# A change to a kernel

A Trainium2 kernel in raw Bass. Each change is traced through the code before it is run; then its result is given, and at the end why.

## The inputs

From the reference program:

~~~python
D_MODEL = 1024
BATCH = 1
SEQ = 256
DEPTH = 2
GRID_W = 64
CTX_LEN = 256
HEAD_DIM = 64
N_SLOTS = D_MODEL // HEAD_DIM
CONV_CH = D_MODEL // 2
CONV_W = 3
NA_HEADS = N_SLOTS // 2
NA_ROWS = 8
NA_COLS = 16
SWA_HEADS = N_SLOTS // 2
SWA_KV_HEADS = max(1, SWA_HEADS // 4)
SWA_WINDOW = 128
BLOCK = 128
DIFF_HEADS = N_SLOTS // 4
D_FF = 256 * math.ceil(8 * D_MODEL / 3 / 256)
N_EXPERTS = 8
TOP_K = 2
D_FF_EXPERT = D_FF // 2
ROPE_THETA = 10000.0
EPS = 1e-6
NEG = -1e30
N_EVEN = (DEPTH + 1) // 2
N_ODD = DEPTH // 2
NA_W = NA_HEADS * HEAD_DIM
EV_Q = 3 * CONV_CH + NA_W
EV_KV = 2 * NA_W
EV_OUT = CONV_CH + NA_W
C_Q = SWA_HEADS * HEAD_DIM
C_KV = SWA_KV_HEADS * HEAD_DIM
D_QK = DIFF_HEADS * 2 * HEAD_DIM
D_V = DIFF_HEADS * 2 * HEAD_DIM
OD_Q = C_Q + D_QK
OD_KV = 2 * C_KV + D_QK + D_V
OD_OUT = C_Q + D_V
NORM_EPS = 1e-6
D_FF_2 = 2816
CONV_CH_2 = 1024
CONV_WIDTH = 31
SSM_D_INNER = 1024
SSM_HEAD_DIM = 64
SSM_HEADS = SSM_D_INNER // SSM_HEAD_DIM
SSM_GROUPS = 2
def setup_inputs(seed=0):
    out = dict(first_inputs(seed))
    for name, value in second_inputs(seed + 1).items():
        if name != "x":
            out[name + "_2"] = value
    return out
def setup_inputs(seed=0):
    import zlib
    import numpy as np
    out = dict(_drawn_inputs(seed))
    spreads = {}
    factors = {'ev_q_g': 8.0,
     'ev_k_g': 8.0,
     'ev_rpb': 8.0,
     'od_cq_g': 8.0,
     'od_ck_g': 8.0,
     'od_sink': 8.0,
     'od_dq_g': 6.592,
     'od_dk_g': 3.808,
     'od_lam_q1': 2.892,
     'od_lam_k2': 4.086,
     'od_subln_g': 3.364,
     'conv_dw_b_2': 2.708,
     'conv_ln_b_2': 5.211,
     'ssm_conv_b_2': 3.173}
    for name, (base, spread) in spreads.items():
        noise = np.random.default_rng([zlib.crc32(name.encode()), seed]).standard_normal(out[name].shape)
        drawn = base * np.exp(spread * noise) if base else spread * noise
        out[name] = jnp.asarray(drawn.astype(out[name].dtype))
    for name, factor in factors.items():
        out[name] = (out[name] * factor).astype(out[name].dtype)
    return out
~~~

## The kernel

This version passes the check below. Parts that the changes do not touch are left out, as marked.

~~~python
from contextlib import ExitStack
import concourse.bass as bass
from concourse import mybir
import numpy as np
F32 = mybir.dt.float32
F32R = mybir.dt.float32r
ACT = mybir.ActivationFunctionType
ALU = mybir.AluOpType
AX = mybir.AxisListType
P = 128
TOK = 256
NT = TOK // P
D = 1024
KD = D // P
# ... lines 15 to 51 left out
        self.eng, self.sem, self.plan, self.key, self.n = eng, sem, plan, key, 0
# ... lines 53 to 66 left out
    after = (i[:, None] > i[None, :]) * 1.0
# ... lines 68 to 73 left out
    before = np.broadcast_to((e[None, :] < e[:, None]).reshape(1, -1) * 1.0, (P, EXPERTS * EXPERTS))
# ... lines 75 to 97 left out
def program(nc, a, out, plan):
# ... lines 99 to 102 left out
    def sem(name):
        if name not in sems:
            sems[name] = ctx.enter_context(nc.semaphore(name))
        return sems[name]
# ... lines 107 to 118 left out
    spad = sb("spad", [P, KD, P], F32R)
    kb = sb("kb", [P, 5 * P + 64 + 2 + TOK + 1])
    ident, upto, after = kb[:, 0:P], kb[:, P:2 * P], kb[:, 2 * P:3 * P]
    pick_lat, pick_ctx = kb[:, 3 * P:4 * P], kb[:, 4 * P:5 * P]
    before = kb[:, 5 * P:5 * P + 64]
# ... lines 124 to 148 left out
    def region(prefix, **parts):
        inner = ExitStack()
        got = {}
        for name, (shape, dt) in parts.items():
            got[name] = inner.enter_context(nc.sbuf_tensor(f"{prefix}_{name}", shape, dt))
# ... lines 154 to 186 left out
    psum = [ctx.enter_context(nc.psum_tensor(f"bank{i}", [P, N], F32)) for i in range(8)]
    G, U, O, T = psum[0:2], psum[2:4], psum[4:6], psum[6:8]
# ... lines 189 to 226 left out
    class Split:
# ... lines 228 to 278 left out
        def first(self):
            self.until = None
            for _ in range(2):
# ... lines 282 to 284 left out
    class Use:
# ... lines 286 to 289 left out
        def tile_by_tile(self, xh, xl, k0, kt, n, banks, start, stop, mark=False):
            cut = 1 if kt == 2 else 2
            for t, bank in enumerate(banks):
# ... lines 293 to 296 left out
                for j, (b0, b1) in enumerate(((0, cut), (cut, kt))):
# ... lines 298 to 300 left out
                    for k in range(b0, b1):
                        xk_h, xk_l = xh[:, k0 + k, tok], xl[:, k0 + k, tok]
                        w_h, w_l = whi[s][:, k - b0, 0:n], wlo[s][:, k - b0, 0:n]
                        nc.tensor.matmul(bank[:, 0:n], xk_h, w_h, start=start and k == 0, stop=False)
                        nc.tensor.matmul(bank[:, 0:n], xk_h, w_l, start=False, stop=False)
                        ins = nc.tensor.matmul(bank[:, 0:n], xk_l, w_h, start=False, stop=stop and k == kt - 1)
# ... lines 307 to 312 left out
        def unit(self, xh, xl, k0, kt, n, banks, start, stop):
# ... lines 314 to 316 left out
            for j, (b0, b1) in enumerate(((0, cut), (cut, kt))):
# ... lines 318 to 322 left out
                for t, bank in enumerate(banks):
                    for k in range(b0, b1):
# ... lines 325 to 329 left out
                        nc.tensor.matmul(bank[:, 0:n], xk_h, whi[s][:, wk, 0:n], start=first, stop=False)
                        ins = nc.tensor.matmul(bank[:, 0:n], xk_h, wlo[s][:, wk, 0:n], start=False,
                                               stop=last and xl is None)
                        if xl is not None:
                            ins = nc.tensor.matmul(bank[:, 0:n], xk_l, whi[s][:, wk, 0:n], start=False,
# ... lines 335 to 391 left out
    class FfnPe(Ffn):
# ... lines 393 to 400 left out
        def pair(self, n, former, also=None):
            self.eng.wait_ge(sem("silu_done"), self.pairs.at(0))
            self.s.unit(xhi, xlo, 0, 4, n, G, True, False)
# ... lines 404 to 407 left out
            self.s.unit(xhi, xlo, 4, 4, n, G, False, True)
            self.eng.wait_ge(sem("product_ready"), self.pairs.at(0))
            self.eng.wait_ge(sem("y_done"), self.ys.at(0))
            self.s.unit(xhi, xlo, 0, 4, n, U, True, False)
            self.s.unit(xhi, xlo, 4, 4, n, U, False, True)
            self.pairs.n += 1
        def down(self, f, by_tile=False):
            ws = widths(f)
            last_tile = (len(ws) - 1) * 4
            for c, banks in enumerate((O, U)):
# ... lines 418 to 431 left out
    class FfnAct(Ffn):
# ... lines 433 to 445 left out
        def pair(self, n, former, tile, roots=None):
            def silu():
# ... lines 448 to 450 left out
                for t in range(NT):
                    ins = nc.scalar.activation(sg[:, t, 0:n], G[t][:, 0:n], ACT.Silu,
# ... lines 453 to 459 left out
        def down(self, f, post=None):
            ws = widths(f)
            last = len(spans(f // P)) - 1
            for c, banks in enumerate((O, U)):
                for n, _ in enumerate(spans(f // P)):
# ... lines 465 to 470 left out
    class FfnDve(Ffn):
# ... lines 472 to 483 left out
        def pair(self, n, former, tile, also=None, roots=None):
            def product():
# ... lines 486 to 488 left out
                for t in range(NT):
                    if self.raw:
                        ins = nc.vector.scalar_tensor_tensor(out=hs[:, t, 0:n], in0=U[t][:, 0:n], scalar=row_root(t),
                                                             in1=sg[:, t, 0:n], op0=ALU.mult, op1=ALU.mult)
                        continue
                    ins = nc.vector.tensor_tensor(hs[:, t, 0:n], sg[:, t, 0:n], U[t][:, 0:n], ALU.mult)
# ... lines 495 to 500 left out
        def down(self, f, post=None):
            ws = widths(f)
            last = len(spans(f // P)) - 1
            for c, banks in enumerate((O, U)):
# ... lines 505 to 511 left out
                for n, _ in enumerate(spans(f // P)):
# ... lines 513 to 564 left out
    def project_pe(e, s, xs, cols_, tag, extra=None, order=None, by_tile=False):
        for i, c in enumerate(blocks(cols_, order)):
            n = min(N, cols_ - c)
            if e.outs.n >= 3:
                e.eng.wait_ge(sem("out_done"), e.outs.n - 2)
            total = sum(k for _, _, k in xs)
            done = 0
            for xh, xl, k in xs:
                for k0 in range(0, k, 4):
                    banks = (G, U, O)[e.outs.n % 3]
# ... lines 575 to 582 left out
    def project_act(e, s, k, cols_, to, extra=None, post=None, order=None, scale=None, roots=None):
        for i, c in enumerate(blocks(cols_, order)):
            n = min(N, cols_ - c)
            banks = (G, U, O)[e.outs.n % 3]
            def take():
                if post:
                    post(c // N, banks)
                    e.eng.sem_inc(sem("out_done"), 1)
# ... lines 591 to 596 left out
                ins.then_inc(sem("out_done"), 1)
            for u in range(k // P // 4):
                if post and c + N >= cols_ and u == k // P // 4 - 1:
                    s.last(lambda done: post(1, banks, done))
                    e.eng.sem_inc(sem("out_done"), 1)
# ... lines 602 to 606 left out
    def project_dve(e, s, k, cols_, extra=None, post=None, order=None):
        for i, c in enumerate(blocks(cols_, order)):
            banks = (G, U, O)[e.outs.n % 3]
# ... lines 610 to 636 left out
    def norm_banks(e, projection):
        if not projection:
            return U + O
        pairs = [G, U, O]
        pairs.pop(e.outs.n % 3)
        return pairs[0] + pairs[1]
    def norm_act(e, src, tag, scale, shift, *deps):
        banks = norm_banks(e, tag[:3] == "in_")
        rms_act(e, src, tag, *deps)
        for k in range(KD):
            if k % 2 == 0:
                e.after(f"{tag}:xT{k // 2}")
            bank = banks[k // 2][:, (k % 2) * TOK:(k % 2) * TOK + TOK]
            bias = shift(k) if shift else 0.0
            e.put(nc.scalar.activation(xf[:, k, :], bank, ACT.Identity, bias=bias, scale=scale(k)),
# ... lines 652 to 664 left out
            e.link(nc.vector.tensor_copy(hi[:, sl, :].rearrange(flat), xf[:, sl, :].rearrange(flat)))
            e.put(nc.vector.tensor_tensor(lo[:, sl, :].rearrange(flat), xf[:, sl, :].rearrange(flat),
                                          hi[:, sl, :].bitcast(F32).rearrange(flat), ALU.subtract),
                  (f"{tag}:x{b}", tag + ":x"))
    def norm_pe(e, tag, *deps):
        banks = norm_banks(e, tag[:3] == "in_")
        e.after(*deps)
        for t in range(NT):
            e.after(f"{tag}:xn{t}")
            for b in range(4):
                for k in range(2):
                    c = k * TOK + t * P
                    kk = 2 * b + k
                    ins = nc.tensor.transpose(banks[b][:, c:c + P], tmp[:, t, kk * P:kk * P + P], ident)
                if t == NT - 1:
                    e.put(ins, f"{tag}:xT{b}")
    def turn_banks(e, tag, posted):
        taken = {None: (), "ffn": (1,), "proj": ((e.outs.n - 1) % 3,)}[posted]
        first = e.outs.n % 3 if tag[:3] == "in_" else 0
        pair = next(i for i in (2, 0, 1) if i not in taken and i != first)
        return (G, U, O)[pair], T
    def raw_pe(e, s, tag, of, posted):
        banks = turn_banks(e, tag, posted)
        def turn(t, half):
            e.after(f"{of}:h{t}{half}")
            for k in range(4):
                ins = nc.tensor.transpose(banks[t][half][:, k * P:k * P + P],
                                          h[:, t, (4 * half + k) * P:(4 * half + k) * P + P], ident)
            e.put(ins, f"{tag}:xT{t}{half}")
        turn(0, 0)
        turn(0, 1)
        turn(1, 0)
        def second_tile():
            turn(1, 1)
            e.after(f"{tag}:x10")
        s.needs[(0, 0)] = lambda: e.after(f"{tag}:x00")
        s.needs[(1, 0)] = second_tile
        s.needs[(0, 4)] = lambda: e.after(f"{tag}:x01")
        s.needs[(1, 4)] = lambda: e.after(f"{tag}:x11")
    def raw_act(e, s, tag, of, gain_, posted):
        banks = turn_banks(e, tag, posted)
        def high(t, half):
            e.after(f"{tag}:xT{t}{half}")
            for k in range(4):
                e.put(nc.scalar.activation(xhi[:, 4 * half + k, t * P:t * P + P], banks[t][half][:, k * P:k * P + P],
                                           ACT.Copy, scale=gain_(4 * half + k)), f"{tag}:hi{t}{half}")
        def squares(t):
            e.after(f"{of}:h{t}1")
            e.put(nc.scalar.activation(tmp[:, t, :], h[:, t, :], ACT.Square, scale=D ** -0.5, accum_out=row_root(t)),
                  f"{tag}:ss{t}")
        high(0, 0)
        high(0, 1)
        if posted:
            s.late(0)
        high(1, 0)
        if posted:
            s.late(1)
        squares(0)
        high(1, 1)
        squares(1)
    def raw_dve(e, s, tag, of, gain_, posted):
        banks = turn_banks(e, tag, posted)
        def low(t, half):
            e.after(f"{tag}:hi{t}{half}")
            for k in range(4):
                kk, tok = 4 * half + k, slice(t * P, t * P + P)
                e.put(nc.vector.scalar_tensor_tensor(out=xlo[:, kk, tok], in0=banks[t][half][:, k * P:k * P + P],
                                                     scalar=gain_(kk), in1=xhi[:, kk, tok].bitcast(F32),
                                                     op0=ALU.mult, op1=ALU.subtract), (f"{tag}:x{t}{half}", f"{tag}:x"))
        low(0, 0)
        if posted:
            resid2_dve(e, of, 1, 1)
            s.late(0)
        low(1, 0)
        low(0, 1)
        if posted:
            s.late(1)
        low(1, 1)
    def raw_pool(e, tag):
        for t in range(NT):
# ... lines 745 to 750 stand in the diff
    row1, gates1 = R_F["row"], R_F["gates1"]
    has_columns = lambda c: c // 2 in (0, 1, 3, 4)
    column_part = {0: 0, 1: 1, 3: 2, 4: 3}
    def chunk_pe(e, s, c):
        if c >= 2 and has_columns(c - 2):
            e.after(f"mod1 cols{c - 2}")
        elif c >= 2:
            e.after(f"mod1 row{c - 2}")
        for k0 in (0, 4):
            s.unit(spad, None, k0, 4, N, [O[c % 2]], k0 == 0, k0 == 4)
    def chunk_columns_pe(e, c):
        e.after(f"mod1 row{c}")
        for i in range(4):
            ins = nc.tensor.matmul(O[c % 2][:, 2 * i:2 * i + 2], row1[0:4, c % 2, i * P:i * P + P], pick[0:4, :],
                                   start=True, stop=True)
        e.put(ins, f"mod1 cols_ps{c}")
    def chunk_act(e, c):
        part, c0 = c // 2, c * N % D
        to = row1[0:4, c % 2, :] if has_columns(c) else gates1[0:4, part // 3, c0:c0 + N]
        e.put(nc.scalar.activation(to, O[c % 2][0:4, :], ACT.Copy), f"mod1 row{c}")
    def chunk_columns_dve(e, c):
        e.after(f"mod1 cols_ps{c}")
        part, k0 = c // 2, c % 2 * 4
        bias = cols[:, 4, 8 * part + k0:8 * part + k0 + 4].rearrange("p (k o) -> p k o", o=1).broadcast_to([P, 4, 2])
        e.link(nc.vector.tensor_tensor(mod1[:, column_part[part], k0:k0 + 4, :],
                                       O[c % 2][:, 0:8].rearrange("p (k s) -> p k s", s=2), bias, ALU.add),
               (f"mod1 cols{c}", "mod1:cols"))
        if c % 2 == 1 and part in (1, 4):
            i = part // 4
            for st in range(2):
                e.link(nc.vector.scalar_tensor_tensor(out=scal1[:, i, :, st], in0=mod1[:, 2 * i + 1, :, st],
                                                      scalar=1.0, in1=(gain1, gain2)[i](1), op0=ALU.add,
                                                      op1=ALU.mult), "mod1")
    def dense_mod_pe(e, f, first):
        former = None
        for j, n in enumerate(widths(FF)):
            turn_columns = (lambda c=first + j - 1: chunk_columns_pe(e, c)) \
                if j and has_columns(first + j - 1) else None
            f.pair(n, former, turn_columns)
            chunk_pe(e, f.s, first + j)
            former = n
        e.after(f"mod1 row{first + CHUNKS - 1}")
        f.down(FF)
    def dense_mod_act(e, f, first):
        former = None
        for j, n in enumerate(widths(FF)):
            f.pair(n, former, (j - 1) * 4)
            f.s.step()
            f.s.step(lambda: chunk_act(e, first + j))
            former = n
        f.down(FF)
    def dense_mod_dve(e, f, first):
        former = None
        for j, n in enumerate(widths(FF)):
            c = first + j - 1
            f.pair(n, former, (j - 1) * 4, (lambda: chunk_columns_dve(e, c)) if j and has_columns(c) else None)
            f.s.step()
            f.s.step()
            former = n
        f.down(FF)
    def gates1_pool(e, *deps):
        e.after(*deps)
        for g, part in enumerate((2, 5)):
            side_load(e, gates1[4:5, g, :], a["ada_b"][1:2, part * D:part * D + D], "gates1 bias")
    def gates1_copy_pool(e):
        e.after("res_f1:gate", f"mod1 row{2 * CHUNKS - 1}")
        loaded(e, "gates1 bias", 2)
        side_load(e, gates[0:5, :, :], gates1[0:5, :, :], "gates1")
        loaded(e, "gates1")
    GATES = (psum[6], psum[7])
    def resid_pe(e, tag, pick_, g, *deps, banks=GATES):
        e.after(*deps)
        for c in range(2):
            ins = nc.tensor.matmul(banks[c][:, :], pick_[0:5, :], gates[0:5, g, c * N:c * N + N],
                                   start=True, stop=True)
        e.put(ins, tag + ":gate")
    def resid_dve(e, hh, tag, outs=None, banks=GATES):
        e.after(tag + ":gate")
        if outs is not None:
            e.eng.wait_ge(sem("out_done"), outs)
# ... lines 831 to 862 left out
    def setup_act(e):
        e.after("scol")
        e.link(nc.scalar.activation(ssig[:, :], psum[4][:, 0:16], ACT.Silu), "silu c")
        e.after("spad zero")
        sv = ssig[:, :].rearrange("p (s k) -> p k s", s=2)
        e.link(nc.scalar.activation(spad[:, :, 0:2], sv, ACT.Copy), "spad hi")
    def setup_dve(e):
# ... lines 870 to 872 left out
        e.link(nc.vector.memset(spad[:, :, :].rearrange("p k c -> p (k c)").bitcast(F32), 0.0), "spad zero")
        e.after("spad hi")
        sv = ssig[:, :].rearrange("p (s k) -> p k s", s=2)
        e.link(nc.vector.tensor_tensor(spad[:, :, 2:4], sv, spad[:, :, 0:2].bitcast(F32), ALU.subtract), "spad")
# ... lines 877 to 903 left out
    def mod_chunk_pe(e, s):
        if e.outs.n >= 3:
            e.eng.wait_ge(sem("out_done"), e.outs.n - 2)
        bank = (G, U, O)[e.outs.n % 3][0]
        for k0 in (0, 4):
            s.unit(spad, None, k0, 4, N, [bank], k0 == 0, k0 == 4)
# ... lines 910 to 915 left out
    def mod_pe(e, s, l, ffn):
        e.after("spad")
        e.eng.wait_ge(sem("y_done"), ffn.ys.n)
        for _ in EARLY:
            mod_chunk_pe(e, s)
        e.eng.wait_ge(sem("out_done"), e.outs.n)
# ... lines 922 to 925 left out
    def late_pe(e, s, l, st):
        def turn_():
            e.eng.wait_ge(sem("out_done"), e.outs.n - 1)
# ... lines 929 to 931 left out
    def mod_chunk_act(e, s, c):
        bank = (G, U, O)[e.outs.n % 3][0]
# ... lines 934 to 937 left out
        def take():
            nc.scalar.activation(to, bank[0:4, :], ACT.Copy).then_inc(sem("out_done"), 1)
# ... lines 940 to 958 left out
    def mod_dve(e, s, l):
        for _ in EARLY:
# ... lines 961 to 973 left out
    SC, PT = psum[0:2], psum[2:4]
    ITEM = Count()
    def attn_pe(e, base, items, ready, *deps):
        e.after(*deps)
        last = len(items)
        def scores(i):
# ... lines 980 to 984 left out
            bank = SC[i % 2]
            n = it["n"]
            adds = it["adds"]
            nc_last = nc.tensor.matmul(bank[:, 0:n], it["q"], it["k"], start=True, stop=not adds)
            for j, (l_, r_) in enumerate(adds):
                nc_last = nc.tensor.matmul(bank[:, 0:r_.shape[-1]], l_, r_, start=False, stop=j == len(adds) - 1)
# ... lines 991 to 1106 left out
        both = p_e[:, st, t, 1536:2560].rearrange("p (a h d) -> p a h d", a=2, d=HD)
# ... lines 1108 to 1117 left out
    def even_ctx_dve(e, i, outs):
        if i < NT:
            if i == 0:
                e.eng.wait_ge(sem("out_done"), outs)
# ... lines 1122 to 1137 left out
    def even_lat_act(e, i, outs):
        if i in (6, 7):
            if i == 6:
                e.eng.wait_ge(sem("out_done"), outs + 3)
            even_squares_act(e, 0, i - 6)
    def even_ctx_act(e, i, outs):
        if i == 4:
            even_q_out(e, 0, T)
        if i == 6:
            e.eng.wait_ge(sem("out_done"), outs + 3)
# ... lines 1148 to 1156 left out
        if i == 19:
            even_q_out(e, 1, (G, U, O)[(outs + 10) % 3])
# ... lines 1159 to 1164 left out
    def even_ctx_pe(e, i):
# ... lines 1166 to 1178 left out
        if i == 4:
            e.after("convT0", "qk_e:1")
            e.put(turn_pairs(T, rows_(1), 2048), "kT_ps1")
            e.eng.wait_ge(sem("out_done"), e.outs.n - 1)
            e.put(turn_pairs((G, U, O)[(e.outs.n + 1) % 3], rows_(1), 1536), "qT_ps1")
# ... lines 1184 to 1334 left out
    def odd_q_act(e, i, outs):
        if i in (4, 8):
            e.eng.wait_ge(sem("out_done"), outs + i // 2)
# ... lines 1338 to 1340 left out
    def odd_q_dve(e, i, outs):
        if i == 4:
            e.after("odd tables")
            e.eng.wait_ge(sem("out_done"), outs + 2)
# ... lines 1345 to 1360 left out
    def odd_k_act(e, i, outs):
# ... lines 1362 to 1365 left out
        if i == 4:
            e.eng.wait_ge(sem("out_done"), outs + 2)
# ... lines 1368 to 1380 left out
    def odd_k_dve(e, i, outs):
        if i in (0, 1):
            if i == 0:
                e.eng.wait_ge(sem("out_done"), outs - 1)
            odd_products_dve(e, i, K_PARTS)
            for hd, n, _ in K_PARTS:
# ... lines 1387 to 1418 left out
    def odd_k_pe(e):
        e.eng.wait_ge(sem("out_done"), e.outs.n)
# ... lines 1421 to 1498 left out
    UNITS = [(2, 2, n) for n in widths(FE) for _ in range(PER_PAIR)] + \
        [(min(2, kt), max(0, kt - 2), N) for _ in range(2) for _, kt in EXPERT_SPANS]
# ... lines 1501 to 1509 left out
    def router_pe(e):
        for k in range(KD):
            e.after(f"moe:xf{k}")
            for t in range(NT):
                ins = nc.tensor.matmul(G[t][:, 0:EXPERTS], xf[:, k, t * P:t * P + P],
                                       router[:, k * EXPERTS:(k + 1) * EXPERTS], start=k == 0, stop=k == KD - 1)
        e.put(ins, "logits")
        for t in range(NT):
            for k in range(KD):
                ins = nc.tensor.transpose((T, U)[t][k // 4][:, k % 4 * P:k % 4 * P + P], xf[:, k, t * P:t * P + P],
# ... lines 1520 to 1522 left out
        at = lambda i: G[0][:, 64 + 8 * i:72 + 8 * i]
# ... lines 1524 to 1541 left out
    def router_dve(e):
        e.after("logits")
        for t in range(NT):
            e.link(nc.vector.tensor_copy(logits[:, t, :], G[t][:, 0:EXPERTS]))
# ... lines 1546 to 1552 left out
        e.link(nc.vector.tensor_copy(kept[:, 0, :], G[0][:, 80:88]))
# ... lines 1554 to 1559 left out
        for t in range(NT):
            e.link(nc.vector.tensor_tensor(mask[:, t, :], mask[:, t, :], G[0][:, 64 + 8 * t:72 + 8 * t], ALU.mult))
            picked_dve(e, mask[:, t, :], slot_of[:, t, :])
        select_dve(e, 0)
        for t in range(NT):
            e.after(f"rows_hi{t}")
            for b in range(2):
                rows = slice(b * N, b * N + N)
                e.put(nc.vector.tensor_tensor(xmlo[:, t, rows], (T, U)[t][b][:, :], xmhi[:, t, rows].bitcast(F32),
# ... lines 1569 to 1587 left out
    def router_act(e):
        for t in range(NT):
            e.after(f"rows_ps{t}")
            for b in range(2):
                e.put(nc.scalar.activation(xmhi[:, t, b * N:b * N + N], (T, U)[t][b][:, :], ACT.Copy), f"rows_hi{t}")
# ... lines 1593 to 1599 left out
    FIRST_BANKS = (G + O, T + U)
    def select_pe(e, i):
        banks = G if i else T
# ... lines 1603 to 1611 left out
    def gather_pe(e, i, r, first=None):
        n = wide(i) * P
        for banks, rows in ((first[0:2], xmhi), (first[2:4], xmlo)) if first else ((G, xmhi), (T, xmlo)):
# ... lines 1615 to 1628 left out
    def gather_act(e, i, r):
        w = wide(i)
        e.after(f"moe_ps{i}{r}")
        for banks, x_ in ((G, xhi), (T, xlo)):
# ... lines 1633 to 1636 left out
    def select_act(e, i):
        e.after(f"sel_ps{i}")
        for j in range(wide(i)):
            bank = (G if i else T)[j]
            e.put(nc.scalar.activation(share[:, j:j + 1], bank[:, TOK:TOK + 1], ACT.Copy))
            e.put(nc.scalar.activation(selT[:, i % 2, j, :], bank[:, 0:TOK], ACT.Copy), f"selT{i}")
    def sum_banks(i):
        return [O, T] if wide(i) == 2 else [(G[1], O[1]), (U[1], T[1])]
    def scatter_pe(e, i):
        w = wide(i)
        e.after(f"selT{i}")
        for c in range(2):
            for t in range(NT):
                bank = sum_banks(i)[c][t]
                for j in range(w):
                    for part in (ohi, olo):
                        first = j == 0 and part is ohi and (w == 2 or i == 3)
                        last = j == w - 1 and part is olo and (w == 2 or i == EXPERTS - 1)
                        ins = nc.tensor.matmul(bank[:, :], selT[:, i % 2, j, t * P:t * P + P],
                                               part[:, j, c * N:c * N + N], start=first, stop=last)
        e.put(ins, f"scattered{i}")
    def added_dve(e, i):
        e.after(f"scattered{i}")
        for c in range(2):
            for t in range(NT):
                part = y[:, t, c * N:c * N + N]
                bank = sum_banks(i)[c][t]
                if i == 0:
                    e.put(nc.vector.tensor_copy(part, bank[:, :]), f"added{i}")
                else:
                    e.put(nc.vector.tensor_tensor(part, part, bank[:, :], ALU.add), f"added{i}")
    def experts_pe(e, f):
# ... lines 1669 to 1681 left out
        for i in range(EXPERTS):
            w = wide(i)
            former = None
            for j, n in enumerate(widths(FE)):
# ... lines 1686 to 1688 left out
                s.unit(xhi, xlo, 0, 4, n, G[:w], True, False)
# ... lines 1690 to 1701 left out
                s.unit(xhi, xlo, 4, 4, n, G[:w], False, True)
                e.eng.wait_ge(sem("product_ready"), f.pairs.at(0))
                e.eng.wait_ge(sem("y_done"), f.ys.at(0))
                s.unit(xhi, xlo, 0, 4, n, U[:w], True, False)
                s.unit(xhi, xlo, 4, 4, n, U[:w], False, True)
# ... lines 1707 to 1709 left out
            for c, banks in enumerate((O, U)):
# ... lines 1711 to 1738 left out
    def experts_act(e, f):
        s = f.s
        def turned_hi(i, n, tile):
            def work():
                e.eng.wait_ge(sem("turned"), f.pairs.at(0))
                for hi_, _, bank in turned_views(i, n, tile):
                    ins = nc.scalar.activation(hi_, bank, ACT.Copy)
# ... lines 1746 to 1749 left out
        for i in range(EXPERTS):
            w = wide(i)
            former = None
            for j, n in enumerate(widths(FE)):
                def silu():
                    e.eng.wait_ge(sem("product_ready"), f.pairs.at(0))
                    for t in range(w):
                        ins = nc.scalar.activation(sg[:, t, 0:n], G[t][:, 0:n], ACT.Silu)
# ... lines 1758 to 1773 left out
            s.step(lambda: out_hi(0, O))
# ... lines 1775 to 1780 left out
            s.step(lambda: out_hi(1, U))
            f.ys.n += 2
    def experts_dve(e, f):
        s = f.s
        def turned_lo(i, n, tile):
            def work():
                e.eng.wait_ge(sem("turned_hi"), f.pairs.at(0))
                for hi_, lo_, bank in turned_views(i, n, tile):
                    ins = nc.vector.tensor_tensor(lo_, bank, hi_.bitcast(F32), ALU.subtract)
# ... lines 1790 to 1792 left out
        for i in range(EXPERTS):
            w = wide(i)
            former = None
            for j, n in enumerate(widths(FE)):
                def product():
# ... lines 1798 to 1800 left out
                    for t in range(w):
                        ins = nc.vector.scalar_tensor_tensor(out=hs[:, t, 0:n], in0=sg[:, t, 0:n],
                                                             scalar=share[:, t:t + 1], in1=U[t][:, 0:n],
# ... lines 1804 to 1821 left out
            s.step(lambda: out_lo(0, O))
            s.step()
            s.step()
            s.step(lambda: out_lo(1, U))
# ... lines 1826 to 2093 left out
    def ssm_pe(e):
# ... lines 2095 to 2127 left out
        def diagonal(i):
            c, quad_ = i // 4, i % 4
            bank = psum[4 + 2 * c + quad_ // 2]
            for j in range(4):
                hd = quad_ * 4 + j
                ins = nc.tensor.matmul(bank[:, (hd % 8) * HD:(hd % 8) * HD + HD], mt[i % 2][:, j, :],
# ... lines 2134 to 2287 left out
    def dil_pe(e, i):
        if 1 <= i <= 6:
            r = i - 1
            e.eng.wait_ge(sem("out_done"), e.outs.n - 1)
# ... lines 2292 to 2357 left out
    with ctx:
        block = ctx.enter_context(nc.Block())
        @block.sync
        def _(sp):
# ... lines 2362 to 2366 left out
            for _ in range(2):
# ... lines 2368 to 2378 left out
                    sp.wait_ge(sem("dve_done"), n)
# ... lines 2380 to 2394 left out
            if STAGES == 4:
                for _ in range(2):
# ... lines 2397 to 2401 left out
                    sp.wait_ge(sem("dve_done"), n)
# ... lines 2403 to 2405 left out
        def _(g):
# ... lines 2407 to 2446 left out
        def _(act):
# ... lines 2448 to 2523 left out
        def _(dve):
# ... lines 2525 to 2541 left out
            e.eng.wait_ge(sem("out_done"), e.outs.n)
# ... lines 2543 to 2576 left out
                resid_dve(e, h, "res_o", e.outs.n)
            if on(4):
                moe_norm_dve(e)
                router_dve(e)
                experts_dve(e, f)
                resid_dve(e, h, "res_m", banks=(psum[0], psum[6]))
            if on(5):
                roots = lambda tag: lambda: e.after(f"{tag}:root0", f"{tag}:root1")
                raw_dve(e, s, "a0", "res_m", lambda k: gain_b2(0, 0)[:, k:k + 1], None)
                dense(f, post_dve(e, "ra0", 0), roots("a0"))
                raw_dve(e, s, "in_h", "ra0", lambda k: gain_b2(0, 2)[:, k:k + 1], "ffn")
                s.with_(lambda i: head_dve(e, i))
                project_dve(e, s, D, HYB - SSM_H)
                s.with_(None)
                e.eng.wait_ge(sem("out_done"), e.outs.n)
                conf_dve(e)
                ssm_dve(e)
                norm_dve(e, y, "ssm", (R_G2["x2hi"], R_G2["x2lo"]))
                rh = post_dve(e, "rh", 1)
                project_dve(e, s, 2 * D, D, post=lambda c, banks, done=None: rh(c, banks, done) if done
                            else e.link(rh(c, banks)))
            if on(6):
                for i, (tag, l, g_, of, posted) in enumerate((("a1", 0, 4, "rh", "proj"), ("b0", 1, 0, "ra1", "ffn"))):
                    raw_dve(e, s, tag, of, lambda k: gain_b2(l, g_)[:, k:k + 1], posted)
                    dense(f, post_dve(e, "r" + tag, 2 + i), roots(tag))
                raw_dve(e, s, "in_at", "rb0", lambda k: gain_b2(1, 2)[:, k:k + 1], "ffn")
                project_dve(e, s, D, QKV)
                every, raw_take = dil_every(e, ATT0[4])
                attn_dve(e, ATT0[4], A_ITEMS, None, every=every)
                raw_take(5)
                merge_dve(e, ATT0[4])
                cut_x(e, "cat_a", range(2), lambda b: f"att_a:oT{b}")
                rat = post_dve(e, "rat", 4)
                project_dve(e, s, D // 2, D, post=lambda c, banks, done=None: rat(c, banks, done) if done
                            else e.link(rat(c, banks)))
                raw_dve(e, s, "b1", "rat", lambda k: gain_b2(1, 4)[:, k:k + 1], "proj")
                dense(f, post_dve(e, "rb1", 5), roots("b1"))
                resid2_dve(e, "rb1", 1, 1)
        @block.tensor
        def _(pe):
            e = Engine(pe, "pe")
            s = Use(pe)
            f = FfnPe(pe, s)
            pe.sem_inc(sem("turned"), 1)
            setup_pe(e)
            mod_pe(e, s, 0, f)
            for st in range(2):
                norm_pe(e, f"in_e{st}")
                follow(e, s, f"in_e{st}")
                chunks = late_pe(e, s, 0, st)
                def also(i):
                    chunks(i)
                    if st:
                        even_ctx_pe(e, i)
                project_pe(e, s, [(xhi, xlo, KD)], 6 * N, f"in_e{st}", also, EV_ORDER)
            e.eng.wait_ge(sem("out_done"), e.outs.n)
            for st in range(2):
                if st:
                    conv_pe(e, 1)
                def ready(e, i):
                    if st == 0 and i % NT == 0:
                        e.after(f"bias{i // NT}")
                attn_pe(e, ATT0[st], E_ITEMS[st], ready, f"qT{st}", "kT0", "kT1", "qT1", f"convT{st}", f"convU{st}",
                        f"odd zeros{st}")
                heads_out_pe(e, f"att_e{st}")
                follow(e, s, f"cat_e{st}")
                project_pe(e, s, [(xhi, xlo, KD)], D, f"out_e{st}")
                resid_pe(e, f"res_e{st}", (pick_lat, pick_ctx)[st], 0)
            if on(2):
                for st in range(2):
                    norm_pe(e, f"ff{st}")
                    follow(e, s, f"ff{st}")
                    dense_mod_pe(e, f, st * CHUNKS)
                    resid_pe(e, f"res_f{st}", (pick_lat, pick_ctx)[st], 1)
            if on(3):
                for st, n in enumerate((OW, OW - OQ)):
                    norm_pe(e, f"in_o{st}")
                    follow(e, s, f"in_o{st}")
                    project_pe(e, s, [(xhi, xlo, KD)], n, f"in_o{st}", (lambda i: odd_q_pe(e, i)) if st else None)
                odd_k_pe(e)
# ... lines 2657 to 2673 stand in the diff
                project_pe(e, s, [(xhi, xlo, KD)], HYB - SSM_H, "in_h", lambda i: head_pe(e) if i == 0 else None)
# ... lines 2675 to 2681 stand in the diff
                for tag, of, posted in (("a1", "rh", "proj"), ("b0", "ra1", "ffn")):
                    raw_pe(e, s, tag, of, posted)
                    dense(f)
                raw_pe(e, s, "in_at", "rb0", "ffn")
                project_pe(e, s, [(xhi, xlo, KD)], QKV, "in_at", lambda i: dil_pe(e, i))
# ... lines 2687 to 2693 stand in the diff
                dense(f)
def kernel(**inputs):
    import concourse.bacc as bacc
    from concourse.bass_utils import run_bass_kernel_spmd as run
    arrays = {k: np.ascontiguousarray(v) for k, v in inputs.items()}
    arrays.update(constants())
    rows, width = TOK // 64, 64
    r, c = np.arange(rows), np.arange(width)
    dr = np.clip(np.arange(rows)[None, :] - r[:, None] + 7, 0, 14)
    dc = np.clip(c[None, :] - c[:, None] + 15, 0, 30)
    laid = arrays["ev_rpb"][0][:, dr[:, None, :, None], dc[None, :, None, :]]
    laid = laid.reshape(8, NT, P, TOK).transpose(0, 2, 1, 3)
    arrays["k_rpb"] = np.ascontiguousarray(laid.reshape(8, P, NT * TOK))
    def build(plan):
        nc = bacc.Bacc("TRN2", target_bir_lowering=False, num_devices=1)
        aps = {k: nc.dram_tensor(f"in_{k}", v.shape, mybir.dt.from_np(v.dtype), kind="ExternalInput").ap()
               for k, v in arrays.items()}
        o = nc.dram_tensor("out_0", (1, TOK, D), F32, kind="ExternalOutput").ap()
        program(nc, aps, o, plan)
        return nc
    plan = {"old": {}, "dry": True, "stop": STOP}
    build(plan)
    plan = {"old": plan["new"], "dry": False, "stop": STOP}
    nc = build(plan)
    res = run(nc, [{f"in_{k}": v for k, v in arrays.items()}], core_ids=[0])
    return res.results[0]["out_0"]
~~~

## The check

Each version is built for the chip and then run in the instruction-level simulator with its race detector on. The run must end, and the outputs must be finite and agree with the reference within bounds. A version can fail by a data race, a semaphore race, a deadlock, NaN or inf, wrong values, a read of memory that it has not written, or a refusal by the build. The simulator fills memory that was never written with NaN and refuses most reads of bytes that still belong to an earlier tile.

## Change 1, to the kernel above

~~~diff
--- before.py
+++ after.py
@@ -745,6 +745,9 @@
             e.after(f"{tag}:ss{t}")
             e.link(nc.gpsimd.tensor_scalar(row_root(t), row_root(t), EPS, None, ALU.add))
             e.link(nc.gpsimd.tensor_tensor(row_root(t), row_root(t), mhalf[:, 0:1], ALU.pow), f"{tag}:root{t}")
+    def idle_products(bank, n):
+        for _ in range(n):
+            nc.tensor.matmul(bank[:, :], spad[:, 0, :], spad[:, 0:4, :], start=True, stop=True)
     def follow(e, s, tag, pairs=4):
         for b in range(pairs):
             s.needs[2 * b] = lambda b=b: e.after(f"{tag}:x{b}")
@@ -2657,17 +2660,20 @@
                 attn_pe(e, ATT0[2], W_ITEMS, None, "ckT", "dkT", "dkT0", "qoT1", "band")
                 heads_out_pe(e, "att_w")
                 attn_pe(e, ATT0[3], D_ITEMS, None, "att_w:oT")
+                idle_products(psum[0], 18)
                 heads_out_pe(e, "att_d")
                 follow(e, s, "cat_o")
                 project_pe(e, s, [(xhi, xlo, KD)], D, "out_o")
                 loaded(e, "gates1")
                 resid_pe(e, "res_o", pick_lat, 0)
             if on(4):
+                idle_products(psum[6], 14)
                 norm_pe(e, "moe")
                 router_pe(e)
                 experts_pe(e, f)
                 resid_pe(e, "res_m", pick_lat, 1, banks=(psum[0], psum[6]))
             if on(5):
+                idle_products(psum[7], 7)
                 raw_pe(e, s, "a0", "res_m", None)
                 dense(f)
                 raw_pe(e, s, "in_h", "ra0", "ffn")
@@ -2675,7 +2681,9 @@
                 e.eng.wait_ge(sem("out_done"), e.outs.n)
                 conf_pe(e)
                 ssm_pe(e)
+                idle_products(psum[6], 11)
                 norm_pe(e, "ssm")
+                idle_products(psum[6], 18)
                 e.after("ssm:x")
                 project_pe(e, s, [(xhi, xlo, KD), (R_G2["x2hi"], R_G2["x2lo"], KD)], D, "out_h", by_tile=True)
             if on(6):
@@ -2687,7 +2695,9 @@
                 e.eng.wait_ge(sem("out_done"), e.outs.n)
                 attn_pe(e, ATT0[4], A_ITEMS, lambda e, i: e.after(f"raw{i // 8 - 2}") if i % 8 == 0 and i >= 16
                         else None, "dilqk2", "dilqk5", "masks", "qa last zeros")
+                idle_products(psum[0], 18)
                 heads_out_pe(e, "att_a", lambda t: tmp[:, 1, :] if t else raw_out(0))
+                idle_products(psum[0], 6)
                 follow(e, s, "cat_a", 2)
                 project_pe(e, s, [(xhi, xlo, KD // 2)], D, "out_a", by_tile=True)
                 raw_pe(e, s, "b1", "rat", "proj")
~~~

### Trace

1. The hunks, in order.
 - `idle_products(bank, n)`: n matmuls, stationary `spad[:, 0, :]`, moving `spad[:, 0:4, :]`, each `start=True, stop=True` over the full bank. No wait, no increment.
 - Odd block: psum[0] ×18 between `attn_pe(... D_ITEMS ...)` and `heads_out_pe`.
 - `on(4)`: psum[6] ×14 ahead of `norm_pe(e, "moe")`.
 - `on(5)`: psum[7] ×7 ahead of `raw_pe(... "a0", "res_m" ...)`.
 - After `ssm_pe`: psum[6] ×11, then ×18 after `norm_pe(e, "ssm")`.
 - `on(6)`: psum[0] ×18 before and ×6 after `heads_out_pe(e, "att_a", ...)`.

2. Operands. `spad` is [128, 8, 128] F32R. The stationary slice has 128 columns. The moving slice is 4 × 128 = 512 columns. The output `bank[:, :]` is [128, N]; with `U[t][:, 0:n]` and 128 × 4 column packing elsewhere, N = 512 fp32 = 2048 bytes, one bank. Are the spad bytes written? `setup_dve` memsets all of spad, ACT fills columns 0:2, DVE fills 2:4 and posts `"spad"`; `mod_pe` begins with `e.after("spad")` on this same PE queue. The values are finite. This closes for operand contents: the helper only destroys what its target bank holds, so each call depends on whether the bank is free.

3. psum[0] after D_ITEMS. `SC = psum[0:2]`, `bank = SC[i % 2]`. Could ACT or DVE still be reading scores? The value product of an item needs its probabilities, hence its scores read, but the waits are in left-out lines of `attn_pe`. The dependence makes this bank plausible; the printed lines do not close it fully.

4. psum[6] ×14. The PE order is now:
 `resid_pe(e, "res_o", pick_lat, 0)`
 `idle_products(psum[6], 14)`
 `norm_pe(e, "moe")`.
 `resid_pe` has default `banks=GATES`, and `GATES = (psum[6], psum[7])`. For c = 0 it writes psum[6] with gate columns 0..511; for c = 1 it writes psum[7] with 512..1023. Then `e.put(ins, tag + ":gate")` announces them. The consumer is `resid_dve(e, h, "res_o", e.outs.n)`, also with default GATES, starting at `e.after(tag + ":gate")` and then `e.eng.wait_ge(sem("out_done"), outs)`.

5. Is there a PE wait between the gate matmuls and the first idle matmul? `idle_products` has none, `e.put` only announces, and `if on(4):` emits nothing. The first later wait is `e.after(f"{tag}:xn{t}")` in `norm_pe`, after all 14 products. Before the change that wait preceded any new PE write: the moe norm takes `h`, the result of this residual, so it covered the DVE gate reads transitively. The idle products come before that cover.

6. Trip by trip: the gate matmul c = 0 fills psum[6], c = 1 fills psum[7] and its completion releases DVE. PE goes straight on to idle product 0 into psum[6], replacing gate columns with spad products, then 1 through 13. DVE can read psum[6] only after the c = 1 completion, and nothing orders that read before or after these writes. The Trainium skill's PSUM page calls a TensorE write alongside another engine's access to one bank × quadrant a collision, which the chip neither stalls nor arbitrates. The body of `resid_dve` is left out, but gates produced only in those banks have to be read from them. The suspicion stands: an unordered write and read.

7. psum[7] ×7. `resid_pe(... "res_m" ..., banks=(psum[0], psum[6]))` leaves psum[7] clear of gates. But `sum_banks(7)` for a narrow expert is `[(G[1], O[1]), (U[1], T[1])]`, and T[1] is psum[7]. `scatter_pe` closes that group at i = EXPERTS - 1, and DVE reads its banks after `scattered7`. `resid_pe` is called with no deps, and no printed PE wait on that read precedes the idle writes. The tail of `experts_pe` is left out, so this is a likely second race rather than a proven one.

8. SSM calls. `diagonal` uses `psum[4 + 2 * c + quad_ // 2]`, so c = 1 includes psum[6]; its readers and the closing waits are left out. The ×18 call follows `norm_pe`, whose banks for tag "ssm" are U + O = psum[2..5], disjoint from psum[6]. No new conflict with that norm.

9. The att_a calls. Before `heads_out_pe` the case matches step 3. The ×6 call depends on the banks of `heads_out_pe`, left out. `project_pe` may later take G, but as a PE write it follows in queue order and its first matmul starts a fresh group.

10. Weighing. No added wait exists, so deadlock and semaphore faults have no source; operand shapes are legal. The first fault met is psum[6] after `res_o`, where idle products overwrite announced gate values with no order against the DVE consumer on any schedule. The possible psum[7] race comes later. Overwritten gates would also give wrong values, but the race detector should report the unordered accesses first. The forecast is a data race on PSUM.

Verdict before the run: it fails with a data race (chance of passing: 4 in 100).

### Result

The version failed with a data race.

~~~text
PsumBankConflict: PSUM bank conflict (core 0): DVE READ(bank6) and the earlier PE WRITE(bank6) both use PSUM bank 6, partitions 0-31, and nothing orders them: the earlier instruction is PE instruction #4288 and engine DVE is only synchronized with PE instructions through #4274.
Prior Instruction I-16000 :  PE Matmult out=[dt.float32@bank6_set:[[512, 128], [1, 512]]] in=[dt.float32r@spad_set:[[1024, 128], [1, 512]], dt.float32r@spad_set:[[1024, 128], [1, 128]]] start_tensor_calc=True stop_tensor_calc=True tile_size=(128, 128) tile_position=(0, 0) 
Current Instruction I-7946 : DVE TensorTensor wait:S[out_done]>=38 out=[dt.float32@y_set:[[2048, 128], [1, 512]]] in=[dt.float32@y_set:[[2048, 128], [1, 512]], dt.float32@bank6_set:[[512, 128], [1, 512]]] op=AluOpType.mult  update:S[dve_done]++1
~~~

## Trying a fix

Step 6 found it: PE #4288 is the fourteenth idle product after gate matmul #4274, and DVE I-7946 reads gates in bank6. `psum[4]` holds nothing live there. Step 7's bank moves likewise; the eleven SSM products, likely racing readers of `diagonal`, take `ssm:xn0` and norm bank `psum[2]`.

~~~diff
--- before.py
+++ after.py
@@ -2668,5 +2668,5 @@
                 resid_pe(e, "res_o", pick_lat, 0)
             if on(4):
-                idle_products(psum[6], 14)
+                idle_products(psum[4], 14)
                 norm_pe(e, "moe")
                 router_pe(e)
@@ -2674,5 +2674,5 @@
                 resid_pe(e, "res_m", pick_lat, 1, banks=(psum[0], psum[6]))
             if on(5):
-                idle_products(psum[7], 7)
+                idle_products(psum[4], 7)
                 raw_pe(e, s, "a0", "res_m", None)
                 dense(f)
@@ -2682,5 +2682,6 @@
                 conf_pe(e)
                 ssm_pe(e)
-                idle_products(psum[6], 11)
+                e.after("ssm:xn0")
+                idle_products(psum[2], 11)
                 norm_pe(e, "ssm")
                 idle_products(psum[6], 18)
~~~

With 38 blocks issued, the last two used G and U, so psum[4] is outside both the projection and the gates. After the experts, psum[4] should already be split into `ohi` and `olo` before the last scatter. The SSM wait is the one `norm_pe` makes before writing psum[2]. The risk left is in psum[0] around the attention outputs, where the six products after `heads_out_pe` may strike a bank still being read. Chance of passing: 70 in 100.

The patched version passed the check.

The run confirms that the patched version is free of the reported race; it was not run on a chip. Changing the bank of the fourteen products cures that fault. That `psum[4]` is free, and that the SSM products raced, were guesses at left-out lines. The seven-product and SSM hunks were not tested alone. The wait for `ssm:xn0` may be more order than needed: it gives up those eleven products' overlap with the work before that event. Waiting ahead of the fourteen products for an event that follows the last gate read would be another place to mend; whether `moe:xn0` is such an event rests on left-out lines.

## Why change 1 failed

The deciding rule is the detector's: two engines may not use one PSUM bank and the same partitions with nothing ordering the pair. The code adds that gates must survive until they are read. Before the change, the `moe:xn0` wait in `norm_pe` stood ahead of any new PE write, and the transposes after it go to `U + O`, not to `psum[6]`.

A chip could be harmed too: nothing keeps the products from destroying gate values before or during the DVE read. By the Trainium skill's PSUM page, an overlap of the two engines in one bank × quadrant also raises `PSUM_COLLISION` without stalling. Not run on a chip.

The trace in hindsight. The forecast was right, and steps 4 to 6 decided it. One claim of step 5 is not shown: `moe:xn0` names the first tile's event, and the lines that post it are left out, so the print does not establish that it covered every gate read. The forecast does not need that claim. Steps 3, 8 and 9 left doubts on left-out lines. The patched version keeps the psum[0] calls of steps 3 and 9 and the eighteen psum[6] products of step 8, so the check accepts them. Step 7's suspected second race on psum[7] was not run to a verdict: the first run stopped earlier, and the patched version moves that call to psum[4]. Step 8's eleven products also moved, to psum[2] behind a wait, so the result does not settle whether they raced on psum[6].

To carry over. When filler matmuls are inserted after a PE write that another engine consumes, check that something, such as a PE wait, orders the last read of whichever bank they overwrite before the first of them. A bank that has only just been announced has no such order until a wait supplies it.
